# A change to a kernel

A Trainium2 kernel in raw Bass. Each change is traced through the code before it is run; then its result is given, and at the end why.

## The inputs

From the reference program:

~~~python
D_MODEL = 1024
BATCH = 1
SEQ = 128
DEPTH = 1
DEC_BATCH = 1
DEC_SEQ = 256
PAST_LEN = 128
GRID_W = 64
D_MIX = D_MODEL
D_RNN = D_MIX // 2
D_FOURIER = D_MIX - D_RNN
RNN_HEADS = 8
RNN_HEAD_DIM = D_RNN // RNN_HEADS
CONV_W = 4
CONV_LEFT = 2
RG_C = 8.0
FOURIER_GROUPS = 4
FOURIER_GROUP_DIM = D_FOURIER // FOURIER_GROUPS
D_IN = 2 * D_RNN + D_FOURIER
N_GROUPS = 4
EXPERTS_PER_GROUP = 4
N_EXPERTS = N_GROUPS * EXPERTS_PER_GROUP
TOP_K = 2
D_EXPERT = D_MODEL // 2
ALPHA = (2.0 * DEPTH) ** 0.25
BETA = (8.0 * DEPTH) ** -0.25
LN_EPS = 1e-5
N_MOD = 6
kernel_name = "hybrid_rglru_fnet_hmoe_flow_step"
~~~

The reference program's inputs, by name, type and shape:

~~~text
x_prompt: float32 [1, 128, 1024]
x_sample: float32 [1, 256, 1024]
state_rglru: float32 [1, 1, 2, 512]
c: float32 [1, 1024]
c_ctx: float32 [1024]
ln_in_g: float32 [1024]
ln_in_b: float32 [1024]
w_ada: float32 [1, 1024, 6144]
b_ada: float32 [1, 6144]
w_in: float32 [1, 1024, 1536]
conv_w: float32 [1, 4, 512]
conv_b: float32 [1, 512]
rg_wa: float32 [1, 2, 8, 64, 64]
rg_ba: float32 [1, 2, 512]
rg_wi: float32 [1, 2, 8, 64, 64]
rg_bi: float32 [1, 2, 512]
rg_lam: float32 [1, 2, 512]
fn_w: float32 [1, 4, 128, 128]
fn_b: float32 [1, 512]
w_out: float32 [1, 1024, 1024]
ln1_g: float32 [1, 1024]
ln1_b: float32 [1, 1024]
router_g_w: float32 [1, 1024, 4]
router_g_b: float32 [1, 4]
router_e_w: float32 [1, 1024, 16]
router_e_b: float32 [1, 16]
ex_w_gate: float32 [1, 16, 1024, 512]
ex_w_up: float32 [1, 16, 1024, 512]
ex_w_down: float32 [1, 16, 512, 1024]
ln2_g: float32 [1, 1024]
ln2_b: float32 [1, 1024]
~~~

## The kernel

This version passes the check below. Parts that the changes do not touch are left out, as marked.

~~~python
from contextlib import ExitStack
import numpy as np
import concourse.bass as bass
from concourse import mybir
F32 = mybir.dt.float32
F32R = mybir.dt.float32r
BF16 = mybir.dt.bfloat16
I32 = mybir.dt.int32
ALU = mybir.AluOpType
ACT = mybir.ActivationFunctionType
AX = mybir.AxisListType
P = 128
D = 1024
KD = D // P
SEQ = 128
LAT = 256
TOK = SEQ + LAT
NT = TOK // P
DR = D // 2
CR = DR // P
FG = 4
NE = 16
NG = 4
EPG = NE // NG
FE = D // 2
KF = FE // P
GRID_W = 64
ALPHA = 2.0 ** 0.25
LN_EPS = 1e-5
W = SEQ + 3 + LAT + 1
TC = [0, SEQ + 3, SEQ + 3 + P]
SEG = [(0, SEQ), (SEQ + 3, LAT)]
SEGC = [(0, SEQ), (SEQ, LAT)]
XW = W + 3
UNIT = 4096
RING = 6
SLOTS = 7
NP1 = 17
HALF = P // 2
CAP = P
PASSES = TOK // CAP
NSLOT = 2 * TOK
HS = NSLOT // 2
XCOL = NSLOT + CAP
NU = 3 * NE
LAST = NE - 1
G2_AT = NE - 3
C_ID = 0
C_COD16 = 128
C_COD4 = C_COD16 + 16
C_SUM = C_COD4 + 4
C_ROW = C_SUM + 2
C_SEG = C_ROW + 4
C_IOTA = C_SEG + 3 * NE
NCONST = C_IOTA + NSLOT
F_CH, F_CTX, F_LAT = 0, 256, 384
F_TRI = F_LAT + 2 * LAT
NDFT = F_TRI + 2 * P
A_C, A_CTX, A_BADA, A_LNG, A_LNB, A_CW, A_CB, A_L1G, A_L1B, NA = 0, 8, 16, 64, 72, 80, 96, 100, 108, 116
B_BA, B_BI, B_LAM, B_ST, B_FB, NB = 0, 8, 16, 24, 32, 36
SH1, SC1, G1, SH2, SC2, G2 = range(6)
def constants():
# ... lines 63 to 73 left out
    def dft(n):
        a = 2 * np.pi * (np.outer(np.arange(n), np.arange(n)) % n) / n
        return np.cos(a) / np.sqrt(n), np.sin(a) / np.sqrt(n)
# ... lines 77 to 87 left out
    k = np.tile(np.arange(GRID_W, dtype=np.float32), LAT // GRID_W)[:, None] * freqs[None]
    pos = np.concatenate([np.sin(r), np.cos(r), np.sin(k), np.cos(k)], axis=-1).astype(np.float32)
    return c, f, pos
def build(nc, t):
    ctx = ExitStack()
    with ctx:
        def sem(name):
            return ctx.enter_context(nc.semaphore(name))
        def at(name, off, shape, dt=F32):
            return nc.alloc_sbuf_tensor_at(name, shape, dt, offset=off)
        base = (nc._sbuf_addr_for_side("left") + 31) // 32 * 32
        RB = UNIT * 4
# ... lines 100 to 104 left out
        def keep(name, shape, dt=F32):
            n = int(np.prod(shape[1:])) * (2 if dt == BF16 else 4)
            n = (n + 31) // 32 * 32
            place[0] += n
            return at(name, place[0] - n, shape, dt)
# ... lines 110 to 152 left out
        xTb = at("xTb", rows0, [P, KD // 2, XCOL])
        assert 12288 + KD // 2 * XCOL * 4 <= 26624 and KD // 2 * XCOL * 4 <= 16384
        xs = [at("xs0", A0 + 26624, [P, KD, CAP]), at("xs1", A0 + 30720, [P, KD, CAP])]
        sg = at("sg", A0 + 34816, [P, FE])
# ... lines 157 to 168 left out
        hT = at("hT", B0, [P, KD, W])
        mixT = at("mixT", B0 + 6272, [P, CR, TOK])
        rtmp = at("rtmp", B0 + KD * W * 4, [P, 2, W])
        assert KD * W * 4 + 2 * W * 4 <= RB and 6272 + CR * TOK * 4 <= KD * W * 4 and B0 + RB == rows0
        o = B0 + RB
        gr = at("gr", o, [P, CR, W]); o += CR * W * 4
        xf = at("xf", o, [P, FG, W]); o += FG * W * 4
        Z = at("Z", o, [P, 2, TOK]); o += 2 * TOK * 4
# ... lines 177 to 187 left out
        o += max(3 * 4 * W * 4, 2 * D * 4)
        xc = at("xc", o, [P, CR, W]); o += CR * W * 4
        xpad = at("xpad", o, [P, CR, XW + 1])
        fold = at("fold", o, [P, FG, TOK]); o += CR * (XW + 1) * 4
        lnin = at("lnin", o, [P, 2, D])
        wbd = at("wbd", o, [P, 16, P]); o += 16 * P * 4
        assert o <= B0, (o, B0)
        yfs = at("yfs", B0, [P, CR, TOK])
        assert CR * TOK * 4 <= 6272
        rowA = at("rowA", B0 + 2 * RB, [P, P])
        rowB = at("rowB", B0 + 2 * RB + P * 4, [P, P])
        PS = ctx.enter_context(nc.psum_tensor("PS", [P, 8, 512], F32))
# ... lines 200 to 215 left out
        def unit3(buf, n=512):
            return buf[:, :].rearrange("p (k n) -> p k n", n=n)
        def need(eng, name, value):
            if isinstance(value, int) and value <= 0:
                return
            eng.wait_ge(s[name], value)
        def p1_loaded(eng, u):
            slot = (u + 1) % RING
            eng.wait_ge(ring_in[slot], 16 * ((u + 1) // RING + (slot > 0)))
        block = ctx.enter_context(nc.Block())
        ada = t["w_ada"][0].rearrange("(k p) n -> p k n", p=P)
        win = t["w_in"][0].rearrange("(k p) n -> p k n", p=P)
        wout = t["w_out"][0].rearrange("(k p) n -> p k n", p=P)
        p1_units = ([(ada, SH1 * D), (ada, SC1 * D), (win, 0), (ada, SH1 * D + 512), (ada, SC1 * D + 512)]
                    + [(win, 1024), (win, 512)]
                    + [(ada, G1 * D), (ada, G1 * D + 512), (ada, SH2 * D), (ada, SH2 * D + 512),
                       (ada, SC2 * D), (ada, SC2 * D + 512)]
                    + [(wout, 0), (wout, 512)] + [(ada, G2 * D), (ada, G2 * D + 512)])
        WIN_UNIT = [2, 5, 6]
        used_before = {RING: 1, RING + 1: 2, RING + 2: 5, RING + 3: 5}
        GATE_WITHIN = {5: 1, 6: 3, 10: 5, 11: 7}
        GATE_AFTER = {4: 0, 5: 2, 9: 4, 10: 6}
        ADA = [(SH1, 0), (SC1, 0), (SH1, 1), (SC1, 1), (G1, 0), (G1, 1), (SH2, 0), (SH2, 1), (SC2, 0), (SC2, 1),
               (G2, 0), (G2, 1)]
        ADA_GROUPS = [2, 4, 6, 10, 12]
        ADA_UNIT = [0, 1, 3, 4, 7, 8, 9, 10, 11, 12, 15, 16]
        ADA_COUNT = [1, 2, 3, 4, 8, 9, 10, 11, 12, 13, 16, 17]
        ABANK = [6, 6, 4, 6] + [6, 4] * 3 + [6, 6]
        experts = [
            t["ex_w_gate"][0].rearrange("e (k p) n -> p e k n", p=P),
            t["ex_w_up"][0].rearrange("e (k p) n -> p e k n", p=P),
            t["ex_w_down"][0].rearrange("e (k p) n -> p e k n", p=P),
        ]
        ring_base = [sum(1 for u in range(NP1) if (u + 1) % RING == k) if k < RING else 0 for k in range(SLOTS)]
        def unit(e, j):
            if j < 2:
                return j if e == 0 else 3 * e - 1 + j
            return min(3 * e + 4, NU - 1)
        order = sorted((unit(e, j), e, j) for e in range(NE) for j in range(3))
        def loaded(eng, v):
            eng.wait_ge(ring_in[v % SLOTS], 16 * (ring_base[v % SLOTS] + v // SLOTS + 1))
        def weights(v, n=512):
            return unit3(ring[v % SLOTS], n)
        def used(eng, v):
            need(eng, "unit_used", v + 1)
        def tokens_of(eng, e):
            return eng.value_load(cnt[0:1, 1 + e:2 + e], min_val=0, max_val=TOK)
        def fork(eng, n, few, many):
            with eng.If(n > HALF):
                many()
            with eng.Else():
                few()
        def most_of(eng):
            return eng.value_load(cnt[0:1, 0:1], min_val=0, max_val=TOK)
        def overflow(eng, most, body):
            with eng.If(most > CAP):
                with eng.Fori(1, PASSES) as pb:
                    with eng.If(most > pb * CAP):
                        with eng.Fori(0, NE) as e:
                            body(pb * NE + e - NE, pb, e)
        def c_banks(e, i):
            if e == LAST:
                return (5, 0, 3)[i]
            if e == LAST - 1:
                return (0, 5, 0)[i]
            return 5
        def y_parts(e):
            return (yh2, yl2) if e == LAST else (yh, yl)
        @block.sync
        def _(sp):
            for i in range(NT):
                tokens = t["x_prompt"][0] if i == 0 else t["x_sample"][0, (i - 1) * P:i * P]
                sp.dma_start(xn[:, i, :], tokens).then_inc(x_in[i], 16)
                if i > 0:
                    sp.dma_start(pos[:, i - 1, :], t["pos"][(i - 1) * P:i * P]).then_inc(pos_in[i - 1], 16)
            for u, (src, c0) in enumerate(p1_units):
                if u >= RING:
                    sp.wait_ge(s["p1_used"], used_before.get(u, u + 1 - RING))
                sp.dma_start(unit3(ring[(u + 1) % RING]), src[:, :, c0:c0 + 512]).then_inc(ring_in[(u + 1) % RING], 16)
                if u == 6:
                    sp.wait_ge(s["zeroed"], 1)
                    for gi, n in enumerate(("rg_wa", "rg_wi")):
                        for h in range(2):
                            sp.dma_start(wbd[64 * h:64 * h + 64, 8 * gi:8 * gi + 8, 64 * h:64 * h + 64],
                                         t[n][0].rearrange("d (c q) i j -> q i (d c) j", q=2)[h]).then_inc(s["wbd_in"], 16)
                    sp.dma_start(fnw[:, :, :], t["fn_w"][0].rearrange("g i j -> i g j")).then_inc(s["smallw_in"], 16)
                    sp.dma_start(dft[:, :], t["dft"]).then_inc(s["smallw_in"], 16)
                if u == 12:
                    sp.dma_start(cst[:, C_IOTA:], t["const"][:, C_IOTA:]).then_inc(s["iota_in"], 16)
            for v, e, j in order:
                if v < RING:
                    sp.wait_ge(s["p1_used"], NP1 + 1 - RING + v)
                elif v < SLOTS:
                    sp.wait_ge(s["x1_done"], NT)
                else:
                    sp.wait_ge(s["unit_used"], v - SLOTS + 1)
                sp.dma_start(weights(v, D if j == 2 else 512), experts[j][:, e]).then_inc(ring_in[v % SLOTS], 16)
            sp.wait_ge(s["unit_used"], NU - SLOTS + 1)
            for r, n in enumerate(("ln2_g", "ln2_b")):
                sp.dma_start(ln2[:, r, :], t[n].partition_broadcast(P)).then_inc(s["ln2_in"], 16)
            sp.wait_ge(s["route_done"], 1)
            most = most_of(sp)
            def again(k, pb, e):
                sp.wait_ge(s["ov_acc"], k * NT + 1)
                for j in range(3):
                    sp.dma_start(unit3(ring[j], D if j == 2 else 512),
                                 experts[j][:, bass.ds(e, 1)].rearrange("p a k n -> p (a k) n")).then_inc(s["ov_in"], 16)
            overflow(sp, most, again)
            for i in range(NT):
                sp.wait_ge(s["fin_done"], i + 1)
                dst = t["y_prompt"][0] if i == 0 else t["y_sample"][0, (i - 1) * P:i * P]
                sp.dma_start(dst, y12[:, i, :]).then_inc(s["out_done"], 16)
            sp.wait_ge(s["out_done"], 16 * NT)
        @block.scalar
        def _(act):
            n_step = [0]
            def root(n):
                i = n % NT
                act.wait_ge(s["var_done"], n + 1)
                act.activation(stat[:, i, 13:14], stat[:, i, 13:14], ACT.Sqrt).then_inc(s["root_done"], 1)
            def link(ins):
                n_step[0] += 1
                ins.then_inc(s["act_step"], 1)
                act.wait_ge(s["act_step"], n_step[0])
            act.dma_start(rowA[0:NA, :], t["colsA"]).then_inc(s["rowA_in"], 16)
            act.dma_start(cst[:, 0:C_IOTA], t["const"][:, 0:C_IOTA]).then_inc(s["const_in"], 16)
            act.dma_start(rowB[0:NB, :], t["colsB"]).then_inc(s["rowB_in"], 16)
            act.wait_ge(s["cols_sb"], 1)
            for q, c0 in enumerate((A_CTX, A_C)):
                act.activation(cond[:, :, q], cols[:, c0:c0 + KD], ACT.Exp, scale=-1.0).then_inc(s["cond_done"], 1)
            act.activation(spl[:, 0, :], cols[:, NA + B_LAM:NA + B_LAM + 8], ACT.Abs).then_inc(s["act_step"], 1)
            n_step[0] += 1
            act.wait_ge(s["act_step"], n_step[0])
            act.activation(spl[:, 1, :], spl[:, 0, :], ACT.Exp, scale=-1.0).then_inc(s["cond_done"], 1)
            def ada_rows(n):
                act.wait_ge(s["p1_used"], ADA_COUNT[n])
                need(act, "modT_ps", n)
                act.copy(mrow[:, :], PS[:, ABANK[n], :]).then_inc(s["mrow_sb"], 1)
            def x_cols(i):
                if i == 0:
                    act.wait_ge(s["zeroed"], 3)
                for hf in range(2):
                    act.wait_ge(s["xT_ps"], 2 * i + hf + 1)
                    act.copy(hT[:, 4 * hf:4 * hf + 4, TC[i]:TC[i] + P],
                             PS[:, 2 * i + hf, :].rearrange("p (k n) -> p k n", n=P)).then_inc(s["xT_sb"], 1)
            root(0)
            x_cols(0)
            root(1)
            x_cols(1)
            ada_rows(0)
            root(2)
            x_cols(2)
            for n in range(1, 4):
                ada_rows(n)
            def gate(it):
                c, d = it // 2, it % 2
                q = it % 4
                act.wait_ge(s["gate_ps"], it + 1)
                if it >= 4:
                    act.wait_ge(s["scan_done"], it - 3)
                if it >= 2:
                    act.wait_ge(s["rec_v"], it - 1)
                tr, a_, q_, v_ = rtmp[:, it % 2], gtmp[:, 0, q], gtmp[:, 1, q], gtmp[:, 2, q]
                if it == 0:
                    act.wait_ge(s["ln_xhat"], NT)
                link(act.activation(tr, PS[:, 4, 0:W], ACT.Tanh, bias=bga[:, 4 * d + c:4 * d + c + 1], scale=0.5))
                act.activation(q_, PS[:, 5, 0:W], ACT.Tanh, bias=bga[:, 8 + 4 * d + c:9 + 4 * d + c], scale=0.5)\
                    .then_inc(s["gate_act"], 1)
                sc = spl[:, 5, 4 * d + c:4 * d + c + 1]
                act.activation(v_, tr, ACT.Tanh, bias=sc, scale=sc).then_inc(s["ta_done"], 1)
                act.activation(a_, tr, ACT.Exp, bias=sc, scale=sc).then_inc(s["ta_done"], 1)
                act.wait_ge(s["ta_done"], 2 * it + 2)
                act.activation(tr, a_, ACT.Square).then_inc(s["sq_done"], 1)
            def mult(b):
                act.wait_ge(s["rec_v"], 4 * b + 4)
                act.activation(gtmp[:, 2], gtmp[:, 2], ACT.Sqrt, scale=-1.0).then_inc(s["mult_done"], 1)
            def gelu_tanh(c):
                act.wait_ge(s["gelu_t"], c + 1)
                act.activation(gt[:, :], gt[:, :], ACT.Tanh, scale=float(np.sqrt(2 / np.pi)))\
                    .then_inc(s["gelu_th"], 1)
            for w in range(12):
                if w in GATE_WITHIN:
                    gate(GATE_WITHIN[w])
                if w % 4 == 3:
                    act.wait_ge(s["p1_used"], 5 + w // 4)
                else:
                    act.wait_ge(s["win_ps"], w + 1 - w // 4)
                c = w % 4
                src = PS[:, w % 4, 0:W]
                if w < 4:
                    act.copy(xpad[:, c, 2:2 + W], src).then_inc(s["win_sb"], 1)
                elif w < 8:
                    act.copy(xf[:, c, :], src).then_inc(s["win_sb"], 1)
                else:
                    act.copy(gr[:, c, :], src).then_inc(s["win_sb"], 1)
                if w in GATE_AFTER:
                    gate(GATE_AFTER[w])
                if w == 6:
                    mult(0)
                if w == 8:
                    act.wait_ge(s["maps_ps"], 1)
                    act.copy(maps[:, :, :], PS[:, 6:8, :]).then_inc(s["maps_sb"], 1)
            def z_copy(g):
                act.wait_ge(s["z_ps"], g + 1)
                if g >= 2:
                    act.wait_ge(s["f_ps"], g - 1)
                act.copy(Z[:, g % 2, :], PS[:, 6 + g % 2, 0:TOK]).then_inc(s["z_sb"], 1)
            z_copy(0)
            mult(1)
            z_copy(1)
            gelu_tanh(0)
            z_copy(2)
            z_copy(3)
            for c in range(1, CR):
                gelu_tanh(c)
            act.wait_ge(s["z_ps"], FG)
            for r, n in enumerate(("ln_in_g", "ln_in_b")):
                act.dma_start(lnin[:, r, :], t[n + "_row"].partition_broadcast(P)).then_inc(s["lnin_in"], 16)
            act.wait_ge(s["smallw_in"], 32)
            act.copy(tri_ones[:, :, :], dft[:, F_TRI:].rearrange("p (a n) -> p a n", n=P)).then_inc(s["tri_done"], 1)
            for n in range(4, 10):
                ada_rows(n)
            act.wait_ge(s["yr_done"], CR)
            for r in range(6):
                act.wait_ge(s["row_ps"], r + 1)
                act.copy(rows[:, r, :], PS[:, 6:8, :].rearrange("p a n -> p (a n)")).then_inc(s["row_sb"], 1)
                if r == 1:
                    root(NT)
                if r == 0:
                    for k, n in enumerate(("ln1_g", "ln1_b")):
                        act.dma_start(rows[:, 6 + k, :], t[n].partition_broadcast(P)).then_inc(s["ln1_in"], 16)
            def h2_copies(i):
                act.wait_ge(s["h2T_ps"], i + 1)
                act.copy(h2T[:, :, i * P:(i + 1) * P], PS[:, 2 * i:2 * i + 2, :].rearrange("p a (k n) -> p (a k) n", n=P))\
                    .then_inc(s["h2T_sb"], 1)
            def h2_high(i):
                act.wait_ge(s["h2_done"], i + 1)
                if i == 0:
                    act.wait_ge(s["p1_used"], 15)
                act.copy(h2H[:, i, :], tts[i]).then_inc(s["h2hi"], 1)
            root(NT + 1)
            ada_rows(10)
            h2_high(0)
            h2_copies(0)
            root(NT + 2)
            ada_rows(11)
            h2_high(1)
            h2_copies(1)
            h2_copies(2)
            h2_high(2)
            act.wait_ge(s["assign_done"], 1)
            act.activation(rt[:, 6, :, 0:NG], rt[:, 5, :, 0:NG], ACT.Exp).then_inc(s["pos_pool"], 1)
            act.activation(rs[:, 5, :], rs[:, 4, :], ACT.Exp).then_inc(s["pos_pool"], 1)
            def x_out(n):
                h, k = n // KD, n % KD
                act.wait_ge(s["disp_ps"], n + 1)
                dst = (xTa if k < KD // 2 else xTb)[:, k % (KD // 2), h * HS:(h + 1) * HS]
                act.copy(dst, PS[:, 4 + n % 4, 0:HS]).then_inc(s["disp_sb"], 1)
            act.wait_ge(s["route_done"], 1)
            for n in range(KD):
                if n == 0:
                    act.wait_ge(s["h2lo"], NT)
                    act.wait_ge(s["lg_ps"], 1)
                x_out(n)
            act.wait_ge(s["prow_ps"], 1)
            act.copy(Prow[:, :, :], PS[:, 2:4, 0:TOK]).then_inc(s["prow_sb"], 1)
            for n in range(KD, 2 * KD):
                x_out(n)
            counts = {}
            def x_in(e):
                n = counts[e] = tokens_of(act, e)
                off = act.value_load(cnt[0:1, 1 + NE + e:2 + NE + e], min_val=0, max_val=NSLOT)
                dst = xs[e % 2]
                if e == 0:
                    act.wait_ge(s["disp_sb"], 2 * KD)
                    act.wait_ge(s["sel_done"], 2 * NT)
                    act.wait_ge(s["tail0"], 1)
                if e >= 2:
                    used(act, unit(e - 2, 1))
                def few():
                    act.copy(dst[:, 0:KD // 2, 0:HALF], xTa[:, :, bass.ds(off, HALF)])
                    act.copy(dst[:, KD // 2:, 0:HALF], xTb[:, :, bass.ds(off, HALF)]).then_inc(s["xs_ready"], 1)
                def many():
                    act.copy(dst[:, 0:KD // 2, :], xTa[:, :, bass.ds(off, CAP)])
                    act.copy(dst[:, KD // 2:, :], xTb[:, :, bass.ds(off, CAP)]).then_inc(s["xs_ready"], 1)
                fork(act, n, few, many)
            def gate_tanh(e):
                used(act, unit(e, 0))
                need(act, "hid_done", e)
                fork(act, counts[e],
                     lambda: act.activation(sg[:, 0:FE // 2], PS[:, 0, 0:FE // 2], ACT.Tanh, scale=0.5)
                     .then_inc(s["sg_done"], 1),
                     lambda: act.activation(sg[:, :], PS[:, 0, :], ACT.Tanh, scale=0.5).then_inc(s["sg_done"], 1))
            def hid_out(e):
                act.wait_ge(s["ht_ps"], e + 1)
                if e:
                    used(act, unit(e - 1, 2))
                fork(act, counts[e],
                     lambda: act.copy(hTs[:, 0:2, :], PS[:, 2, 0:2 * P].rearrange("p (c n) -> p c n", n=P))
                     .then_inc(s["hts_done"], 1),
                     lambda: act.copy(hTs[:, :, :], PS[:, 2, :].rearrange("p (c n) -> p c n", n=P))
                     .then_inc(s["hts_done"], 1))
            def y_out(e):
                used(act, unit(e, 2))
                if e < LAST:
                    need(act, "c_ps", NT * e)
                need(act, "yl_done", e)
                if e == 0:
                    act.wait_ge(s["disp_sb"], 2 * KD)
                dst = y_parts(e)[0]
                fork(act, counts[e],
                     lambda: act.copy(dst[:, 0:512], PS[:, 3, :]).then_inc(s["yh_done"], 1),
                     lambda: act.copy(dst[:, :], PS[:, 3:5, :].rearrange("p a n -> p (a n)")).then_inc(s["yh_done"], 1))
            x_in(0)
            x_in(1)
            gate_tanh(0)
            def g2_copy(n):
                if n == 0:
                    used(act, unit(NE - 2, 0))
                act.wait_ge(s["g2_ps"], n + 1)
                act.copy(g2r[:, n // 2, (n % 2) * 512:(n % 2 + 1) * 512], PS[:, 7, :]).then_inc(s["g2_sb"], 1)
            for e in range(NE):
                if e + 1 < NE:
                    gate_tanh(e + 1)
                if e == G2_AT:
                    g2_copy(0)
                hid_out(e)
                if e == G2_AT:
                    g2_copy(1)
                if e + 2 < NE:
                    x_in(e + 2)
                if e == G2_AT:
                    g2_copy(2)
                y_out(e)
                if e == G2_AT:
                    g2_copy(3)
            most = most_of(act)
            def again(k, pb, e):
                off = act.value_load(cnt[0:1, bass.ds(pb * NE + e + 1 + NE, 1)], min_val=0, max_val=NSLOT)
                act.wait_ge(s["ov_acc"], k * NT + 1)
                act.copy(xs[0][:, 0:KD // 2, :], xTa[:, :, bass.ds(off, CAP)])
                act.copy(xs[0][:, KD // 2:, :], xTb[:, :, bass.ds(off, CAP)]).then_inc(s["ov_xs"], 1)
                act.wait_ge(s["ov_g"], k + 1)
                act.activation(sg[:, :], PS[:, 0, :], ACT.Tanh, scale=0.5).then_inc(s["ov_sg"], 1)
                act.wait_ge(s["ov_ht"], k + 1)
                act.copy(hTs[:, :, :], PS[:, 2, :].rearrange("p (c n) -> p c n", n=P)).then_inc(s["ov_hts"], 1)
                act.wait_ge(s["ov_y"], k + 1)
                act.copy(yh[:, :], PS[:, 3:5, :].rearrange("p a n -> p (a n)")).then_inc(s["ov_yh"], 1)
            overflow(act, most, again)
            for i in range(NT):
                root(2 * NT + i)
        @block.vector
        def _(dve):
            n_step = [0]
            n_norm = [0]
            def step(ins):
                n_step[0] += 1
                ins.then_inc(s["dve_step"], 1)
            def link(ins):
                step(ins)
                dve.wait_ge(s["dve_step"], n_step[0])
            def norm_var(x, st):
                step(dve.bn_stats(st[:, 0:6], x[:, 0:512]))
                link(dve.bn_stats(st[:, 6:12], x[:, 512:1024]))
                link(dve.bn_aggr(st[:, 12:14], st[:, 0:12].rearrange("p (a b) -> p a b", b=6)))
                dve.tensor_scalar(st[:, 13:14], st[:, 13:14], LN_EPS, None, ALU.add).then_inc(s["var_done"], 1)
            def norm_root(st):
                n_norm[0] += 1
                dve.wait_ge(s["root_done"], n_norm[0])
                link(dve.reciprocal(st[:, 13:14], st[:, 13:14]))
            def norm_stats(x, st):
                norm_var(x, st)
                norm_root(st)
            dve.wait_ge(s["cols_ps"], 1)
            dve.tensor_copy(cols[:, :], PS[:, 0, 0:NA + NB]).then_inc(s["cols_sb"], 1)
            dve.wait_ge(s["cols_sb"], 1)
            dve.wait_ge(s["cond_done"], 3)
            link(dve.tensor_scalar(cond[:, :, :], cond[:, :, :], 1.0, None, ALU.add))
            link(dve.reciprocal(cond[:, :, :], cond[:, :, :]))
            for q, c0 in enumerate((A_CTX, A_C)):
                dve.tensor_tensor(cond[:, :, q], cond[:, :, q], cols[:, c0:c0 + KD], ALU.mult).then_inc(s["cond_done"], 1)
            dve.wait_ge(s["zeroed"], 3)
            dve.wait_ge(s["cond_done"], 5)
            dve.tensor_copy(cond32[:, :, 0:2], cond[:, :, :]).then_inc(s["cond_done"], 1)
            for i in range(NT):
                dve.wait_ge(x_in[i], 16)
                if i > 0:
                    dve.wait_ge(pos_in[i - 1], 16)
                    link(dve.tensor_tensor(xn[:, i, :], xn[:, i, :], pos[:, i - 1, :], ALU.add))
                norm_stats(xn[:, i, :], stat[:, i, :])
                dve.tensor_scalar(xn[:, i, :], xn[:, i, :], stat[:, i, 12:13], stat[:, i, 13:14],
                                  ALU.subtract, ALU.mult).then_inc(s["ln_xhat"], 1)
            def rates():
                dve.tensor_scalar(bga[:, :], cols[:, NA + B_BA:NA + B_BA + 16], 0.5, None, ALU.mult)\
                    .then_inc(s["cond_done"], 1)
                z, w, w2, acc = spl[:, 1, :], spl[:, 2, :], spl[:, 3, :], spl[:, 4, :]
                link(dve.tensor_scalar(w, z, 2.0, None, ALU.add))
                link(dve.reciprocal(w, w))
                link(dve.tensor_tensor(w, w, z, ALU.mult))
                link(dve.tensor_tensor(w2, w, w, ALU.mult))
                link(dve.tensor_scalar(acc, w2, 1.0 / 17, 1.0 / 15, ALU.mult, ALU.add))
                for n in (13, 11, 9, 7, 5, 3, 1):
                    link(dve.tensor_tensor(acc, acc, w2, ALU.mult))
                    link(dve.tensor_scalar(acc, acc, 1.0 / n, None, ALU.add))
                link(dve.tensor_tensor(acc, acc, w, ALU.mult))
                link(dve.tensor_scalar(w, cols[:, NA + B_LAM:NA + B_LAM + 8], -1.0, 0.0, ALU.mult, ALU.max))
                link(dve.scalar_tensor_tensor(out=acc, in0=acc, scalar=2.0, in1=w, op0=ALU.mult, op1=ALU.add))
                dve.tensor_scalar(spl[:, 5, :], acc, -4.0, None, ALU.mult).then_inc(s["cond_done"], 1)
            def mod_out(n):
                c0 = ADA[n][0] * KD + 4 * ADA[n][1]
                dve.wait_ge(s["modT_ps"], next(g for g in ADA_GROUPS if g > n))
                dve.tensor_tensor(modT[:, c0:c0 + 4, :], PS[:, 7, 2 * c0:2 * c0 + 8].rearrange("p (n s) -> p n s", s=2),
                                  cols[:, A_BADA + c0:A_BADA + c0 + 4].unsqueeze(2).broadcast_to([P, 4, 2]),
                                  ALU.add).then_inc(s["mod_sb"], 1)
            def modulate(hf):
                mod_out(2 * hf)
                mod_out(2 * hf + 1)
                dve.wait_ge(s["mod_sb"], 2 * hf + 2)
                k0 = 4 * hf
                sc1 = cmod[:, 0, k0:k0 + 4]
                sh1 = cmod[:, 1, k0:k0 + 4]
                gcol = cols[:, A_LNG + k0:A_LNG + k0 + 4].unsqueeze(2).broadcast_to([P, 4, 2])
                bcol = cols[:, A_LNB + k0:A_LNB + k0 + 4].unsqueeze(2).broadcast_to([P, 4, 2])
# ... lines 639 to 651 left out
            dve.wait_ge(s["zeroed"], 3)
            for c in range(CR):
                dve.wait_ge(s["win_sb"], c + 1)
                for k in range(4):
# ... lines 656 to 665 left out
            def folds():
                dve.wait_ge(s["win_sb"], 8)
                dve.wait_ge(s["conv_done"], CR)
                dve.wait_ge(s["zeroed"], 4)
                for n, (c0, m) in enumerate(SEG):
# ... lines 671 to 716 left out
            dve.wait_ge(s["p1_used"], 7)
            for c in range(CR):
                dve.wait_ge(s["gelu_done"], c + 1)
                for (c0, m), (k0, _) in zip(SEG, SEGC):
# ... lines 721 to 741 left out
            def low_part(i):
                dve.wait_ge(s["h2hi"], i + 1)
                dve.wait_ge(s["h2_done"], i + 1)
                dve.tensor_tensor(h2L[:, i, :], tts[i], h2H[:, i, :].bitcast(F32), ALU.subtract).then_inc(s["h2lo"], 1)
# ... lines 746 to 774 left out
            def wide(v, n):
                return v.unsqueeze(2).broadcast_to([P, NT, n])
            def first_max(x, n, code, oh, mx, tmp):
                link(dve.tensor_reduce(mx, x, AX.X, ALU.max))
                link(dve.tensor_tensor(tmp, x, wide(mx, n), ALU.is_equal))
                cd = cst[:, code:code + n].unsqueeze(1).broadcast_to([P, NT, n])
                link(dve.tensor_tensor(tmp, tmp, cd, ALU.mult))
                link(dve.tensor_reduce(rs[:, 11, :], tmp, AX.X, ALU.max))
                link(dve.tensor_tensor(oh, cd, wide(rs[:, 11, :], n), ALU.is_equal))
# ... lines 784 to 814 left out
            def pick(m):
                h, i = m // NT, m % NT
                need(dve, "sel_done", m - 1)
                dve.tensor_scalar(selA[:, m % 2, :], cst[:, C_IOTA + h * HS:C_IOTA + (h + 1) * HS], pw[:, 0, i:i + 1],
                                  None, ALU.is_equal).then_inc(s["selA_done"], 1)
            def pick2(m):
                h, i = m // NT, m % NT
                dve.wait_ge(s["selA_done"], m + 1)
                if m == 0:
                    dve.wait_ge(s["h2lo"], NT)
                    dve.wait_ge(s["h2T_ps"], NT)
                dve.scalar_tensor_tensor(out=sel[:, i, h * HS:(h + 1) * HS], in0=cst[:, C_IOTA + h * HS:C_IOTA + (h + 1) * HS],
                                         scalar=pw[:, 1, i:i + 1], in1=selA[:, m % 2, :], op0=ALU.is_equal, op1=ALU.add)\
                    .then_inc(s["sel_done"], 1)
# ... lines 829 to 859 left out
            def silu(e):
                counts[e] = tokens_of(dve, e)
                dve.wait_ge(s["sg_done"], e + 1)
                fork(dve, counts[e],
                     lambda: dve.scalar_tensor_tensor(out=sg[:, 0:FE // 2], in0=sg[:, 0:FE // 2], scalar=1.0,
                                                      in1=PS[:, 0, 0:FE // 2], op0=ALU.add, op1=ALU.mult)
                     .then_inc(s["silu_done"], 1),
                     lambda: dve.scalar_tensor_tensor(out=sg[:, :], in0=sg[:, :], scalar=1.0, in1=PS[:, 0, :],
                                                      op0=ALU.add, op1=ALU.mult).then_inc(s["silu_done"], 1))
            def hidden(e):
                used(dve, unit(e, 1))
                dve.wait_ge(s["silu_done"], e + 1)
                need(dve, "ht_ps", e)
                fork(dve, counts[e],
                     lambda: dve.scalar_tensor_tensor(out=hid[:, 0:FE // 2], in0=sg[:, 0:FE // 2], scalar=0.5,
                                                      in1=PS[:, 1, 0:FE // 2], op0=ALU.mult, op1=ALU.mult)
                     .then_inc(s["hid_done"], 1),
                     lambda: dve.scalar_tensor_tensor(out=hid[:, :], in0=sg[:, :], scalar=0.5, in1=PS[:, 1, :],
                                                      op0=ALU.mult, op1=ALU.mult).then_inc(s["hid_done"], 1))
# ... lines 879 to 886 left out
                def rows_of(q):
                    dve.tensor_scalar(seltmp[:, :], Prow[:, 0, :], io[:, q, e:e + 1], None, ALU.is_equal)\
                        .then_inc(s["selA2"], 1)
                    dve.wait_ge(s["selA2"], e + 1)
                    dve.scalar_tensor_tensor(out=selT[e % 2][:, :], in0=Prow[:, 1, :], scalar=io[:, q, e:e + 1],
                                             in1=seltmp[:, :], op0=ALU.is_equal, op1=ALU.add).then_inc(s["selT_done"], 1)
                fork(dve, counts[e], lambda: rows_of(0), lambda: rows_of(1))
            def y_low(e):
                dve.wait_ge(s["yh_done"], e + 1)
                high, low = y_parts(e)
                fork(dve, counts[e],
                     lambda: dve.tensor_tensor(low[:, 0:512], PS[:, 3, :], high[:, 0:512].bitcast(F32), ALU.subtract)
                     .then_inc(s["yl_done"], 1),
                     lambda: dve.tensor_tensor(low[:, :], PS[:, 3:5, :].rearrange("p a n -> p (a n)"),
                                               high[:, :].bitcast(F32), ALU.subtract).then_inc(s["yl_done"], 1))
            def gather(e, i):
                dve.wait_ge(s["c_ps"], NT * e + i + 1)
                b = c_banks(e, i)
                src = PS[:, b:b + 2, :].rearrange("p a n -> p (a n)")
                if e == 0:
                    dve.tensor_scalar(y12[:, i, :], src, comb[:, i, e:e + 1], None, ALU.mult).then_inc(s["acc_done"], 1)
                else:
                    dve.wait_ge(s["acc_done"], NT * (e - 1) + i + 1)
                    dve.scalar_tensor_tensor(out=y12[:, i, :], in0=src, scalar=comb[:, i, e:e + 1], in1=y12[:, i, :],
                                             op0=ALU.mult, op1=ALU.add).then_inc(s["acc_done"], 1)
            def settle(i):
                m = y12[:, i, :]
                if i == 0:
                    dve.wait_ge(s["g2_sb"], 4)
                dve.wait_ge(s["acc_done"], NT * (LAST - 1) + i + 1)
                link(dve.tensor_tensor(m, m, g2r[:, 1 if i else 0, :], ALU.mult))
                step(dve.scalar_tensor_tensor(out=m, in0=xn[:, i, :], scalar=ALPHA, in1=m, op0=ALU.mult, op1=ALU.add))
            def gather_z(e, i):
                b = c_banks(e, i)
                dve.wait_ge(s["c_ps"], NT * e + i + 1)
                dve.wait_ge(s["dve_step"], n_step[0])
                dve.scalar_tensor_tensor(out=gsum[:, :], in0=PS[:, b:b + 2, :].rearrange("p a n -> p (a n)"),
                                         scalar=comb[:, i, e:e + 1], in1=g2r[:, 1 if i else 0, :],
                                         op0=ALU.mult, op1=ALU.mult).then_inc(s["acc_done"], 1)
                dve.wait_ge(s["acc_done"], NT * e + i + 1)
                step(dve.tensor_tensor(y12[:, i, :], y12[:, i, :], gsum[:, :], ALU.add))
# ... lines 928 to 979 left out
            def spread(i):
                st, m = stat[:, i, :], y12[:, i, :]
                if i == 0:
                    dve.wait_ge(s["ln2_in"], 32)
                step(dve.scalar_tensor_tensor(out=m, in0=m, scalar=st[:, 12:13], in1=ln2[:, 0, :],
                                              op0=ALU.subtract, op1=ALU.mult))
                norm_root(st)
                dve.scalar_tensor_tensor(out=m, in0=m, scalar=st[:, 13:14], in1=ln2[:, 1, :],
                                         op0=ALU.mult, op1=ALU.add).then_inc(s["fin_done"], 1)
# ... lines 989 to 995 left out
        def _(pool):
            n_step = [0]
            def link(ins):
                n_step[0] += 1
                ins.then_inc(s["pool_step"], 1)
                pool.wait_ge(s["pool_step"], n_step[0])
# ... lines 1002 to 1008 left out
            def q_item(it):
                pool.wait_ge(s["gate_act"], it + 1)
                g = gtmp[:, 1, it % 4]
                link(pool.tensor_scalar(g, g, 1.0, None, ALU.add))
                pool.tensor_tensor(g, g, xc[:, it // 2, :], ALU.mult).then_inc(s["q_done"], 1)
            pool.wait_ge(s["conv_done"], CR)
            for it in range(8):
                q_item(it)
            for c in range(CR):
                tg, g = gt[:, :], gr[:, c, :]
                if c:
# ... lines 1020 to 1038 left out
            pool.wait_ge(s["st_row"], 1)
            pool.dma_start(t["new_state"], strow[0:2 * CR, :]).then_inc(s["st_out"], 16)
            pool.wait_ge(s["st_out"], 16)
            pool.wait_ge(s["lg_ps"], 1)
# ... lines 1043 to 1046 left out
        def _(pe):
# ... lines 1048 to 1067 left out
            def ada_cols(n):
                c0 = ADA[n][0] * KD + 4 * ADA[n][1]
                if n in ADA_GROUPS:
                    pe.wait_ge(s["mod_sb"], n)
                pe.wait_ge(s["mrow_sb"], n + 1)
                for q in range(4):
                    mm = pe.matmul(PS[:, 7, 2 * (c0 + q):2 * (c0 + q) + 2], mrow[:, q * P:(q + 1) * P],
                                   cst[:, C_SUM:C_SUM + 2], start=True, stop=True)
                mm.then_inc(s["modT_ps"], 1)
            pe.wait_ge(s["cond_done"], 6)
            def x_cols(i):
                pe.wait_ge(s["ln_xhat"], i + 1)
                if i == 0:
                    pe.wait_ge(s["cols_sb"], 1)
                for k in range(KD):
                    mm = pe.transpose(PS[:, 2 * i + k // 4, (k % 4) * P:(k % 4 + 1) * P], xn[:, i, k * P:(k + 1) * P], ident)
                    if k % 4 == 3:
                        mm.then_inc(s["xT_ps"], 1)
# ... lines 1086 to 1092 left out
            def gate(it):
                c, d = it // 2, it % 2
                pe.wait_ge(s["conv_done"], c + 1)
                if it == 0:
                    pe.wait_ge(s["wbd_in"], 64)
                    pe.wait_ge(s["mrow_sb"], 4)
                else:
                    pe.wait_ge(s["gate_act"], it)
                for gi in range(2):
                    mm = pe.matmul(PS[:, 4 + gi, 0:W], wbd[:, 8 * gi + 4 * d + c, :], xc[:, c, :],
                                   start=True, stop=True)
                mm.then_inc(s["gate_ps"], 1)
            def project(w, ks):
# ... lines 1106 to 1113 left out
                for k in ks:
                    if w == 0:
                        pe.wait_ge(s["h_done"], k + 1)
                    mm = pe.matmul(PS[:, w % 4, 0:W], wt[:, k, (w % 4) * P:(w % 4 + 1) * P], hT[:, k, :],
                                   start=(k == 0), stop=(k == KD - 1))
                    if k == KD // 2 - 1 and w in GATE_WITHIN:
                        gate(GATE_WITHIN[w])
                if ks[-1] == KD - 1:
                    mm.then_inc(s["p1_used" if w % 4 == 3 else "win_ps"], 1)
            def chan_maps():
                pe.wait_ge(s["smallw_in"], 32)
                pe.wait_ge(s["mod_sb"], 4)
                pe.wait_ge(s["mrow_sb"], 4)
                for h in range(2):
                    mm = pe.matmul(PS[:, 6 + h, :], dft[:, F_CH + h * P:F_CH + (h + 1) * P],
                                   fnw[:, :, :].rearrange("p g n -> p (g n)"), start=True, stop=True)
                mm.then_inc(s["maps_ps"], 1)
# ... lines 1131 to 1144 left out
            def pos_dft(g):
                pe.wait_ge(s["z_sb"], g + 1)
                z = Z[:, g % 2]
                pe.matmul(PS[:, g, 0:SEQ], z[:, 0:P], dft[:, F_CTX:F_CTX + P], start=True, stop=True)
                for m in range(2):
                    mm = pe.matmul(PS[:, g, SEQ:TOK], z[:, (1 + m) * P:(2 + m) * P],
                                   dft[:, F_LAT + LAT * m:F_LAT + LAT * (m + 1)], start=(m == 0), stop=(m == 1))
                mm.then_inc(s["f_ps"], 1)
# ... lines 1153 to 1180 left out
            def row(r, j, q):
                if r > 0:
                    pe.wait_ge(s["row_sb"], r)
                else:
                    pe.wait_ge(s["mod_sb"], 10)
                if r == 2:
                    pe.wait_ge(s["mod2_done"], 1)
                for k in range(KD):
                    mm = pe.matmul(PS[:, 6 + k // 4, (k % 4) * P:(k % 4 + 1) * P],
                                   modT[:, j * KD + k, q:q + 1].broadcast_to([P, P]), ident, start=True, stop=True)
                mm.then_inc(s["row_ps"], 1)
# ... lines 1192 to 1194 left out
            for i in range(NT):
                for h in range(2):
                    if i == 0:
                        p1_loaded(pe, 13 + h)
                    for n, c in enumerate((4, 5, 6, 7, 0, 1, 2, 3)):
                        x = mixT[:, c, i * P:(i + 1) * P] if c < CR else yfs[:, c - CR, i * P:(i + 1) * P]
                        if h == 0 and i == 0 and c < CR:
                            pe.wait_ge(s["yr_done"], c + 1)
                        mm = pe.matmul(PS[:, 2 * i + h, :], x,
                                       unit3(ring[(14 + h) % RING])[:, c, :], start=(n == 0), stop=(n == KD - 1))
                        if n == KD - 1 and i == NT - 1:
                            mm.then_inc(s["p1_used"], 1)
                        elif n == KD - 1 and h == 1:
                            mm.then_inc(s["mix_ps"], 1)
                        if n % 4 == 3 and n_row < 6 and (i, h) != (0, 0):
                            row(n_row, *row_order[n_row])
                            n_row += 1
            def h2_cols(i):
                pe.wait_ge(s["h2_done"], i + 1)
                for k in range(KD):
                    mm = pe.transpose(PS[:, 2 * i + k // 4, (k % 4) * P:(k % 4 + 1) * P], tts[i][:, k * P:(k + 1) * P], ident)
                mm.then_inc(s["h2T_ps"], 1)
            def logits(i):
                pe.wait_ge(s["h2T_sb"], i + 1)
                for k in range(KD):
                    mm = pe.matmul(PS[:, 0, 20 * i:20 * i + 20], h2T[:, k, i * P:(i + 1) * P], wr[:, k, :],
                                   start=(k == 0), stop=(k == KD - 1))
                return mm
# ... lines 1223 to 1238 left out
            for i in range(NT + 2):
                for j in range(min(i, NT - 1) + 1):
                    mm = pe.matmul(PS[:, 1, NE * i:NE * (i + 1)], tri_ones[:, 0 if j == i else 1, :],
                                   (before16 if i == NT + 1 else marks16)[:, j, :],
                                   start=(j == 0), stop=(i >= NT and j == NT - 1))
                if i < NT:
                    for j in range(NT):
# ... lines 1246 to 1248 left out
            def dispatch(n):
                h, k = n // KD, n % KD
                if n >= 4:
                    pe.wait_ge(s["disp_sb"], n - 3)
                for i in range(NT):
                    if k == 0:
                        pe.wait_ge(s["sel_done"], h * NT + i + 1)
                    for part in (h2H, h2L):
                        mm = pe.matmul(PS[:, 4 + n % 4, 0:HS], part[:, i, k * P:(k + 1) * P],
                                       sel[:, i, h * HS:(h + 1) * HS], start=(i == 0 and part is h2H),
                                       stop=(i == NT - 1 and part is h2L))
                mm.then_inc(s["disp_ps"], 1)
            pe.wait_ge(s["h2hi"], NT)
# ... lines 1262 to 1285 left out
                def few():
                    for k in range(KD):
                        for h in range(2):
                            mm = pe.matmul(PS[HALF * h:HALF * (h + 1), j, 0:FE // 2], x[:, k, 0:HALF],
                                           w[:, k, h * (FE // 2):(h + 1) * (FE // 2)], start=(k == 0), stop=(k == KD - 1))
                    mm.then_inc(s["unit_used"], 1)
                def many():
                    for k in range(KD):
                        mm = pe.matmul(PS[:, j, :], x[:, k, :], w[:, k, :], start=(k == 0), stop=(k == KD - 1))
                    mm.then_inc(s["unit_used"], 1)
                fork(pe, counts[e], few, many)
            def turn(e):
                pe.wait_ge(s["hid_done"], e + 1)
                need(pe, "hts_done", e)
                if e == 0:
                    pe.wait_ge(s["prow_sb"], 1)
                def tiles(n):
                    for c in range(n):
                        mm = pe.transpose(PS[:, 2, c * P:(c + 1) * P], hid[:, c * P:(c + 1) * P], ident)
                    mm.then_inc(s["ht_ps"], 1)
                fork(pe, counts[e], lambda: tiles(2), lambda: tiles(4))
# ... lines 1307 to 1313 left out
                def few():
                    for f in range(KF):
                        x = hTs[:, f % 2, HALF * (f // 2):HALF * (f // 2 + 1)]
                        for h in range(2):
                            mm = pe.matmul(PS[HALF * h:HALF * (h + 1), 3, :], x, w[:, f, h * 512:(h + 1) * 512],
                                           start=(f == 0), stop=(f == KF - 1))
                    mm.then_inc(s["unit_used"], 1)
                def many():
                    for f in range(KF):
                        for h in range(2):
                            mm = pe.matmul(PS[:, 3 + h, :], hTs[:, f, :], w[:, f, h * 512:(h + 1) * 512],
                                           start=(f == 0), stop=(f == KF - 1))
                    mm.then_inc(s["unit_used"], 1)
# ... lines 1327 to 1344 left out
                def few():
                    for q, part in enumerate(parts):
                        for h in range(2):
                            mm = pe.matmul(PS[:, b + h, :], m[HALF * h:HALF * (h + 1), i * P:(i + 1) * P],
                                           part[HALF * h:HALF * (h + 1), 0:512], start=(q == 0), stop=(q == 1))
                    mm.then_inc(s["c_ps"], 1)
                def many():
                    for q, part in enumerate(parts):
                        for h in range(2):
                            mm = pe.matmul(PS[:, b + h, :], m[:, i * P:(i + 1) * P], part[:, h * 512:(h + 1) * 512],
                                           start=(q == 0), stop=(q == 1))
                    mm.then_inc(s["c_ps"], 1)
                fork(pe, counts[e], few, many)
            def g2_row(n):
                need(pe, "g2_sb", n)
                for k in range(KF):
                    mm = pe.matmul(PS[:, 7, k * P:(k + 1) * P],
                                   modT[:, G2 * KD + 4 * (n % 2) + k, n // 2:n // 2 + 1].broadcast_to([P, P]), ident,
                                   start=True, stop=True)
                mm.then_inc(s["g2_ps"], 1)
# ... lines 1365 to 1423 left out
_INS = ["x_prompt", "x_sample", "w_ada", "w_in", "rg_wa", "rg_wi", "fn_w", "w_out", "router_g_w", "router_e_w",
        "router_g_b", "router_e_b", "ex_w_gate", "ex_w_up", "ex_w_down", "ln1_g", "ln1_b", "ln2_g", "ln2_b"]
_COLS_A = ["c", "c_ctx", "b_ada", "ln_in_g", "ln_in_b", "conv_w", "conv_b", "ln1_g", "ln1_b"]
_COLS_B = ["rg_ba", "rg_bi", "rg_lam", "state_rglru", "fn_b"]
def kernel(**inputs):
# ... lines 1429 to 1441 left out
    t = {n: nc.dram_tensor("in_" + n, a.shape, mybir.dt.from_np(a.dtype), kind="ExternalInput").ap()
         for n, a in arrays.items()}
    outs = {"y_prompt": (1, SEQ, D), "y_sample": (1, LAT, D), "new_state": (8, P)}
    for n, shape in outs.items():
        t[n] = nc.dram_tensor("out_" + n, shape, F32, kind="ExternalOutput").ap()
# ... lines 1447 to 1450 left out
~~~

## The check

Each version is built for the chip and then run in the instruction-level simulator with its race detector on. The run must end, and the outputs must be finite and agree with the reference within bounds. A version can fail by a data race, a semaphore race, a deadlock, NaN or inf, wrong values, a read of memory that it has not written, or a refusal by the build. The simulator fills memory that was never written with NaN and refuses most reads of bytes that still belong to an earlier tile. The race detector takes semaphore waits and drains, with what follows from them, as order. Queue order serves between TensorE's matmuls and transposes, except in the row-tile case below; on another engine it does not order a compute instruction's write after an earlier compute instruction's read, whatever the distance. It also counts as data races, when nothing orders them, two engines on one PSUM bank and 32-partition quadrant, reads included; two matmuls from different row tiles of one tiling mode into one bank and quadrant; and two Pool instructions in which different Q7 cores both read or both write the same 16 partitions, the cores being counted from each operand's start partition. A wait on an engine's compute instruction covers its earlier compute instructions. Most reads of SBUF or PSUM bytes last written under another tensor's name are refused, padding included.

## Change 1, to the kernel above

~~~diff
--- before.py
+++ after.py
@@ -421,19 +421,22 @@
                     act.wait_ge(s["f_ps"], g - 1)
                 act.copy(Z[:, g % 2, :], PS[:, 6 + g % 2, 0:TOK]).then_inc(s["z_sb"], 1)
             z_copy(0)
+            z_copy(1)
             mult(1)
-            z_copy(1)
-            gelu_tanh(0)
             z_copy(2)
             z_copy(3)
-            for c in range(1, CR):
-                gelu_tanh(c)
             act.wait_ge(s["z_ps"], FG)
             for r, n in enumerate(("ln_in_g", "ln_in_b")):
                 act.dma_start(lnin[:, r, :], t[n + "_row"].partition_broadcast(P)).then_inc(s["lnin_in"], 16)
             act.wait_ge(s["smallw_in"], 32)
             act.copy(tri_ones[:, :, :], dft[:, F_TRI:].rearrange("p (a n) -> p a n", n=P)).then_inc(s["tri_done"], 1)
-            for n in range(4, 10):
+            gelu_tanh(0)
+            ada_rows(4)
+            gelu_tanh(1)
+            ada_rows(5)
+            gelu_tanh(2)
+            gelu_tanh(3)
+            for n in range(6, 10):
                 ada_rows(n)
             act.wait_ge(s["yr_done"], CR)
             for r in range(6):
~~~

### Trace

1. The diff has one hunk, in the ScalarE block after the `w` loop.
 - `z_copy(1)` moves ahead of `mult(1)`. This touches bank 7, `Z[:, 1, :]`, `z_ps`, `z_sb`, `gtmp[:, 2]`, `rec_v` and `mult_done`.
 - `gelu_tanh(0)` and `gelu_tanh(1..3)` leave their places around `z_copy(2)` and `z_copy(3)`. This touches `gt`, `gelu_t` and `gelu_th`.
 - The `lnin` DMAs and the `tri_ones` copy now precede every `gelu_tanh`.
 - New order at the end: gelu 0, `ada_rows(4)`, gelu 1, `ada_rows(5)`, gelu 2, gelu 3, `ada_rows(6..9)`. This touches `mrow`, banks 6 and 4, `p1_used`, `modT_ps` and `mrow_sb`.

2. Can `z_copy(1)` hang by standing before `mult(1)`? It waits `z_ps >= 2`; with g = 1 there is no `f_ps` wait. `z_copy(0)` already stood before `mult(1)`, and its source spans columns 0:TOK, so both segments of group 0 are formed without `mult_done` = 2. Group 1 uses bank 7, freed by the `maps` copy at w = 8. The body of `chan_dft` is left out. In the printed code `pos_dft(0)` needs only `z_sb` = 1, so PE has no printed need of `mult(1)`.

3. What does `mult(1)` lose by coming later? It waits `rec_v >= 8` and releases the DVE's second batch, whose lines are left out. `z_copy(2)` waits `z_ps` 3 and `f_ps` 1; `z_copy(3)` waits `z_ps` 4 and `f_ps` 2. Their printed producers are TensorE instructions fed by `z_sb`, which ScalarE has now raised to 2. No printed wait runs back to a tanh.

4. Does the Z buffer stay safe? g = 2 rewrites `Z[:, 0]` after `f_ps >= 1`, and g = 3 rewrites `Z[:, 1]` after `f_ps >= 2`. Those are the completions of `pos_dft(0)` and `pos_dft(1)`, the readers. The waits live inside `z_copy` and moved with it.

5. The `lnin` DMA now starts before any gelu. `lnin` and `wbd` share offset `o`: 2 * 1024 * 4 = 8192 bytes against 16 * 128 * 4 = 8192. The readers of `wbd` are the PE gate matmuls. ScalarE waited `gate_ps >= 8` at `gate(7)`, within w = 11, so all sixteen reads have completed. `fold` occupies 6144 bytes of the preceding 6272 and does not reach `lnin`. The DMA sits behind these waits in ScalarE's instruction stream.

6. Could the earlier `tri_ones` copy overwrite live bytes? Its source `dft` is covered by `smallw_in >= 32`. The placement of `tri_ones`, `gt` and `mrow` is left out. In the old order the copy followed `gelu_tanh(3)` with no printed wait on `gelu_done`, while GpSimd's product for c = 3 still uses `gt` and `gr`. The separation from those names therefore cannot have come from the moved tanh calls. Any other hidden alias cannot be judged here.

7. Is each tanh still paired? `gelu_tanh(c)` waits `gelu_t >= c + 1` and raises `gelu_th` in the order c = 0, 1, 2, 3. It works in place on the one `gt`. Each call occurs once, so values end at 4 as before. ScalarE touches `gt` nowhere between calls.

8. First interleaved trip: `ada_rows(4)` waits `p1_used >= 8` and `modT_ps >= 4`, then reads bank 6. Those four column groups come from `ada_rows(0..3)`. Unit 7 loads after `used_before[7]` = 2. All `z_copy` reads of banks 6 and 7 precede it. The `ada_sums` calls are left out. `gelu_tanh(1)` then waits on GpSimd, which needs `gelu_th` = 1 from this queue.

9. Middle trip: `ada_rows(5)` waits `p1_used >= 9` and `modT_ps >= 5`, then reads bank 4. `ada_cols(4)` supplies the fifth count after `mod_sb >= 4` and `mrow_sb >= 5`; `modulate` reaches 4 early and `ada_rows(4)` gives 5. Neither asks for `gelu_done`.

10. Does the `mod_sb >= 6` gate close a cycle? It sits in `ada_cols(6)`, whose count `modT_ps` = 7 is first needed by `ada_rows(7)`. `mod_out(4)` and `mod_out(5)` may stand behind the DVE's `gelu_done` loop. All four tanh calls precede `ada_rows(6)`, so `gelu_done` can reach 4 first. The last trip, `ada_rows(9)`, needs `modT_ps` 9 and `p1_used` 13, as before.

11. `mrow` reuse: each rewrite follows `modT_ps >= n`, the completion of the previous reader. The tanh calls write only `gt`, so `mrow` and PSUM see the same sequence.

12. No fault follows from the printed lines. The riskiest new arrangement is `gelu_tanh(2)` and `gelu_tanh(3)` behind `ada_rows(5)`; `need(act, "modT_ps", n)` with n = 5 closes it, since it stops short of the `mod_sb >= 6` gate. The residual risk is a PE wait in the unseen lines before `ada_sums`. The forecast is a pass.

Verdict before the run: it passes the check (chance of passing: 82 in 100).

### Result

The version passed the check. It also gave the right result on a Trainium2 chip.

## Why change 1 passed

A near version deadlocked:

~~~text
DeadlockException: Deadlock detected!
simulate(): machine quiescent with 10 timeline(s) still parked — deadlock:
  Core 0: ACT waits for PE, PE waits for DVE, DVE waits for PL, PL waits for ACT.
  The program has branches, so an instruction said to be still to come may never run.
  Core 0: ACT is stuck at I-512 (TensorCopy, kernel.py:353): modT_ps (Sem118) is 6 and must be >= 7. PE I-3732 (Matmult, kernel.py:1074) would add 1, but comes 4 instructions after I-3728, where PE is stuck; 5 more instructions would add to it.
[cut]
~~~

From that version to this one:

~~~diff
--- before.py
+++ after.py
@@ -432,8 +432,11 @@
             act.copy(tri_ones[:, :, :], dft[:, F_TRI:].rearrange("p (a n) -> p a n", n=P)).then_inc(s["tri_done"], 1)
             gelu_tanh(0)
-            for n in range(4, 10):
+            ada_rows(4)
+            gelu_tanh(1)
+            ada_rows(5)
+            gelu_tanh(2)
+            gelu_tanh(3)
+            for n in range(6, 10):
                 ada_rows(n)
-                if n < 10 and n % 2 == 0:
-                    gelu_tanh(n // 2 - 1)
             act.wait_ge(s["yr_done"], CR)
             for r in range(6):
~~~

The breakable place is the loop GpSimd, VectorE, TensorE and back to ScalarE. `ada_rows(n)` waits `need(act, "modT_ps", n)`, and the seventh `modT_ps` count comes from `ada_cols(6)`, which first runs `pe.wait_ge(s["mod_sb"], n)` with n = 6. VectorE supplies that count.

In the near version the loop put `gelu_tanh(2)` after `ada_rows(6)` and `gelu_tanh(3)` after `ada_rows(8)`. ScalarE stopped in `ada_rows(7)`: "modT_ps (Sem118) is 6 and must be >= 7". TensorE waited for VectorE, VectorE for GpSimd, and GpSimd for ScalarE, whose remaining `gelu_tanh(3)` stood behind the stuck copy. The message does not name the GpSimd and VectorE semaphores; `gelu_th` and `gelu_done` are likely.

The passing version issues all four tanh calls before `for n in range(6, 10):`. Ahead of them stand only `ada_rows(4)` and `ada_rows(5)`, needing at most `modT_ps` 5, which `ada_cols(4)` gives after `mod_sb` 4. So no `gelu_th` that GpSimd needs waits on the gate at 6. The rule, from code and message, is that a producer must not queue behind a wait its own result must release.

The trace in hindsight. Step 10 decided it: the `mod_sb >= 6` gate, `modT_ps` = 7 first needed by `ada_rows(7)`, and all four tanh calls ahead of `ada_rows(6)`. The near version's message shows that same cycle. Steps 2, 6, 8 and 10 lean on left-out lines: `chan_dft`, the placement of `tri_ones`, `gt` and `mrow`, GpSimd's gelu loop, and VectorE's placing of `mod_out(4)`. The pass settles in the simulator step 12's doubt about an unseen TensorE wait, and step 6's about a hidden alias. The chip run gave the right result as well.

To carry over. When moving work between waits on one engine's queue, follow each wait through the other engines and check that none needs a result this queue produces only later; here count which `ada_rows(n)` first needs a count gated by `mod_sb >= 6`, which is `ada_rows(7)`, and keep every `gelu_tanh` before it.
